# A change to a kernel

A Trainium2 kernel in raw Bass. Each change is traced through the code before it is run; then its result is given, and at the end why.

## The inputs

From the reference program:

~~~python
D_MODEL = 1024
BATCH = 1
SEQ = 512
DEPTH = 2
CHUNK = 64
HEAD_DIM = 64
N_HEADS_A = 8
N_IDX_HEADS = 8
D_IDX = 64
TOPK_MAX = 256
Q_BLOCK = 128
N_HEADS_B = 8
N_PAST_CHUNKS = 8
BAND = (N_PAST_CHUNKS + 1) * CHUNK
REL_LO = -(CHUNK - 1)
REL_HI = 256
N_REL = REL_HI - REL_LO + 1
ROT_DIM = HEAD_DIM // 4
ROPE_THETA = 500000.0
D_FF = -(-8 * D_MODEL // (3 * 256)) * 256
EPS = 1e-6
W_A = N_HEADS_A * HEAD_DIM
W_B = N_HEADS_B * HEAD_DIM
INDEX_SCALE = (D_IDX ** -0.5) * (N_IDX_HEADS ** -0.5)
IN_SIZES = (W_A, HEAD_DIM, HEAD_DIM, N_IDX_HEADS * D_IDX, D_IDX, N_IDX_HEADS,
            W_B, W_B, W_B, D_MODEL, D_MODEL)
D_IN = sum(IN_SIZES)
DEPTH_2 = 1
QBLK = 128
ATT_HEADS = 16
ATT_HEAD_DIM = 64
ATT_WIDTH = ATT_HEADS * ATT_HEAD_DIM
POOL_WINDOWS = (2, 4, 8, 16)
POOL_GROUPS = len(POOL_WINDOWS)
POOL_WIDTH = D_MODEL
POOL_GROUP_DIM = POOL_WIDTH // POOL_GROUPS
SSM_EXPAND = 2
SSM_INNER = SSM_EXPAND * D_MODEL
SSM_HEAD_DIM = 64
SSM_GROUPS = 4
SSM_STATE = 128
def setup_inputs(seed=0):
    out = dict(first_inputs(seed))
    for name, value in second_inputs(seed + 1).items():
        if name != "x":
            out[name + "_2"] = value
    return out
def setup_inputs(seed=0):
    import zlib
    import numpy as np
    out = dict(_drawn_inputs(seed))
    spreads = {}
    factors = {'g_mix': 8.0,
     'b_in': 5.912,
     'qn_a': 8.0,
     'kn_a': 8.0,
     'qn_b': 8.0,
     'kn_b': 8.0,
     'rel_bias': 8.0,
     'g_ffn': 6.229,
     'b_forget_2': 56.264,
     'pool_scale_2': 38.312,
     'conv_b_2': 58.595,
     'd_skip_2': 64.0,
     'ssm_norm_w_2': 39.888,
     'b_ada_2': 4.354,
     'ln_ffn_b_2': 2.848,
     'b_router_2': 3.211,
     'w_attn_o_2': 8.0,
     'dt_bias_2': 6.555,
     'a_log_2': 7.026}
    for name, (base, spread) in spreads.items():
        noise = np.random.default_rng([zlib.crc32(name.encode()), seed]).standard_normal(out[name].shape)
        drawn = base * np.exp(spread * noise) if base else spread * noise
        out[name] = jnp.asarray(drawn.astype(out[name].dtype))
    for name, factor in factors.items():
        out[name] = (out[name] * factor).astype(out[name].dtype)
    return out
~~~

## The kernel

This version passes the check below. Parts that the changes do not touch are left out, as marked.

~~~python
import numpy as np
import concourse.bass as bass
from concourse import mybir
from contextlib import ExitStack, contextmanager
F32 = mybir.dt.float32
F32R = mybir.dt.float32r
I32 = mybir.dt.int32
ALU = mybir.AluOpType
ACT = mybir.ActivationFunctionType
AX = mybir.AxisListType
ds = bass.ds
P = 128
D, SEQ, KC = 1024, 512, 8
QT = SEQ // P
# ... lines 15 to 21 left out
ALPHA = 2 ** 0.25
NEG = -1e30
TAKEN = -3e38
E_N, E_FF = 16, 512
N_BLK = (2 * SEQ + E_N * (P - 1)) // P
# ... lines 27 to 30 left out
    at, out = 0, {}
# ... lines 32 to 42 left out
CST, NCST = column_map([("ident", P), ("blockones", P), ("ones", P), ("rope", P), ("last", P), ("adm", SEQ),
# ... lines 44 to 47 left out
        self.stages, self.inc, self.base, at = stages, {}, {}, dict(start or {})
# ... lines 49 to 54 left out
    def at(self, stage, counter, turn=0, layer=0):
        value = self.base[stage].get(counter, 0) + turn * self.inc[stage].get(counter, 0)
        return layer * self.total.get(counter, 0) + value
# ... lines 58 to 96 left out
    at = SECOND.at("pool", "lin")
# ... lines 98 to 101 left out
    at = SECOND.at("pool", "unit")
# ... lines 103 to 112 left out
        self.landed = [0] * SLOTS
# ... lines 114 to 116 left out
        at = self.offset
# ... lines 118 to 140 left out
        for _ in range(4):
            self.tiles(4)
        for layer in range(LAYERS):
# ... lines 144 to 227 left out
class Steps:
    def __init__(self, eng, sem):
        self.eng, self.sem, self.n = eng, sem, 0
# ... lines 231 to 234 left out
    def tell(self, ins, signal):
        self(ins)
        self.eng.sem_inc(signal, 1)
    def restart(self):
        if self.n:
            self.eng.sem_clear(self.sem)
            self.n = 0
# ... lines 242 to 247 left out
def two_blocks(nc, w_all, vec1_all, vec2_all, consts, x_in, pos_in, cond, rel, out):
    ctx = ExitStack()
    with ctx:
        sems = {}
        def sem(name):
            if name not in sems:
                sems[name] = ctx.enter_context(nc.semaphore(name))
            return sems[name]
# ... lines 256 to 265 left out
        cst = sb("cst", NCST)
        vec = sb("vec", NV1)
        vec2 = sb("vec2", NV2)
        mod = sb("mod", 48)
# ... lines 270 to 276 left out
        abuf = sb("abuf", 14, SEQ)
        qT, kT = [abuf[:, 0, :], abuf[:, 1, :]], [abuf[:, 2, :], abuf[:, 3, :]]
# ... lines 279 to 364 left out
        moe = part(KC, SEQ)
        htok = part(QT, D)
        wdown = part(4 * D)
        gw, rt = part(QT, E_N), [part(QT, E_N) for _ in range(8)]
        weight1, weight2, dest1, dest2 = part(QT), part(QT), part(QT), part(QT)
        n_blocks, ends, base, fits = part(1), part(1), part(1), part(QT)
        past = part(N_BLK)
# ... lines 372 to 378 stand in the diff
        slot_raw = [whole_ring[:, 0:SLOT // 2], whole_ring[:, SLOT:SLOT + SLOT // 2], flat(moe)[:, 0:SLOT // 2],
                    flat(h)[:, 0:SLOT // 2]]
# ... lines 381 to 383 left out
        yb = [flat(abuf[:, n:n + 2, :]) for n in (7, 9)]
        iota, chosen_rows = abuf[:, 7, 0:P], hidb.rearrange("p (a b) -> p a b", b=P)
        position, cum, unit, chosenT = (abuf[:, n, :] for n in (10, 11, 12, 13))
        routed = nc.dram_tensor("routed", ((N_BLK + 1) * P, D), F32, kind="Internal").ap()
# ... lines 388 to 392 left out
        banks = ctx.enter_context(nc.psum_tensor("banks", [P, 8, SEQ], F32))[:, :, :]
        lin, aux = [banks[:, 0, :], banks[:, 1, :]], banks[:, 2, :]
        sc_b, pt_b, ob = [banks[:, 3, :], banks[:, 4, :]], [banks[:, 5, :], banks[:, 6, :]], banks[:, 7, :]
# ... lines 396 to 404 left out
        ident, blockones, ones, rope, last = (col(n, 0, P) for n in ("ident", "blockones", "ones", "rope", "last"))
# ... lines 406 to 410 left out
        aux_full, aux_free, o_upper, o_free = sem("aux_full"), sem("aux_free"), sem("o_upper"), sem("o_free")
# ... lines 412 to 415 left out
        def summed(eng, a):
            eng.wait_ge(aux_full, a + 1)
# ... lines 418 to 430 left out
        def _(sp):
# ... lines 432 to 526 left out
            def down_in(b, par, freed=None):
# ... lines 528 to 530 left out
                sp.dma_start(down[par], part_of(e, 2)).then_inc(sem("wd_in%d" % par), 16)
# ... lines 532 to 547 left out
        def _(pe):
# ... lines 549 to 551 left out
                    taken(pe, p - 2)
                return lin[p % 2]
# ... lines 554 to 559 stand in the diff
                    pe.wait_ge(*ready)
                upper, lower = w_hi[u % SLOTS][:, a:a + m], w_lo[u % SLOTS][:, a:a + m]
# ... lines 562 to 601 left out
            def column_sum(a, src, k, ready=None):
                if k == 0:
                    aux_for(a)
                if ready is not None:
                    ready(k)
                mm = pe.matmul(aux, ones, src(k), start=(k == 0), stop=(k == KC - 1))
                if k == KC - 1:
                    mm.then_inc(aux_full, 1)
            def aux_product(a, lhsT, rhs, m=P, n=SEQ):
                aux_for(a)
                pe.matmul(aux[0:m, 0:n], lhsT, rhs, start=True, stop=True).then_inc(aux_full, 1)
            def aux_transposes(a, src, rows, stride):
# ... lines 614 to 619 left out
                mm.then_inc(aux_full, 1)
# ... lines 621 to 646 left out
            for layer in range(LAYERS):
# ... lines 648 to 667 left out
                def rotate(name, src, n=None):
                    if n is None:
                        taken(pe, lin_of(name))
                    else:
                        pe.wait_ge(sem("normed"), layer * 5 + n + 1)
                    aux_product(sums("r_" + name), rope, src)
# ... lines 674 to 681 left out
                def index_scores(j):
                    prepared("qi%d" % j)
                    for i in range(1, QT):
# ... lines 685 to 688 left out
                        bank = (sc_b, pt_b)[n % 2]
                        for h2 in range(2):
                            rows = slice(HD * h2, HD * h2 + HD)
# ... lines 692 to 697 stand in the diff
                rotate("ka", kaT, 0)
                rotate("ki", raw_of("ki"))
# ... lines 700 to 720 left out
                st, o = at("mix", "step"), at("mix", "o")
# ... lines 722 to 728 left out
                def mix_values(s):
                    j = s // QT
                    if s % QT == 0 and j < 4:
                        prepared("vb%d" % j)
                    if j < 4:
                        v = lambda kt, h2: vtok[j % 2][:, kt, HD * h2:HD * h2 + HD]
                    else:
                        v = lambda kt, h2: va[:, kt, :]
                    values(st + s, s, o + j, v)
                def before_turn(s):
                    j, r = divmod(s, QT)
                    nxt = ["qb2", "qb3", "qa0"][j] if j < 3 else None
                    if j < 3:
                        if r == 0:
                            half("vb%d" % (j + 1), 0)
                        elif r == 1:
                            half(nxt, 0)
                        elif r == 2:
# ... lines 747 to 768 stand in the diff
                    if j < 3:
                        if r == 0:
                            head_norm("kb%d" % (j + 1))
                            half("vb%d" % (j + 1), 1)
                        elif r == 1:
                            turn_values(j + 1)
                        elif r == 2:
# ... lines 776 to 785 stand in the diff
                mix_scores(1)
                half("kb1", 1)
                for s in range(STEPS):
# ... lines 789 to 791 left out
                    before_turn(s)
                    if j < 4:
# ... lines 794 to 801 stand in the diff
                    product(p, [(u, 0, of_h())])
                    if t == 0:
                        mix_values(STEPS - 1)
# ... lines 805 to 812 left out
                for t in range(1, 8):
                    if t > 1:
                        product(at("out", "lin", t), [(at("out", "unit", t), 0, chunks_of(mg_hi, mg_lo, range(KC)))])
# ... lines 816 to 821 stand in the diff
                    for b in range(2):
                        product(at("gu", "lin", t) + b,
                                [(at("gu", "unit", t) + b, 0, chunks_of(hf_hi, h_lo, range(KC)))])
                hidden = [(hid_hi[k], hid_lo[:, k, :], (sem("hid_split"), layer * FF_T + k + 1)) for k in range(FF_T)]
                for t in range(8):
# ... lines 827 to 832 left out
                    for k in ([t - 1] if t in range(1, 7) else [6, 7] if t == 7 else []):
# ... lines 834 to 836 left out
                        else:
                            column_sum(SECOND.at("ln1", "aux"), lambda k: x[:, k, :], k,
                                       lambda k: taken(pe, at("down", "lin", k)))
            at = lambda stage, counter, turn=0: SECOND.at(stage, counter, turn)
            def squares_summed(stage, n):
                for k in range(KC):
# ... lines 843 to 848 stand in the diff
            aux_transposes(at("fd", "aux"), dtT[0:32, :], 0, 32)
            aux_transposes(at("fd", "aux") + 1, acs[0:32, :], 0, 32)
# ... lines 851 to 859 left out
            st = at("att", "step")
# ... lines 861 to 909 left out
            for g in range(4):
# ... lines 911 to 916 stand in the diff
                pooled_product(g, 1)
            def group_sum(i):
                a = at("ssd", "aux", i)
                aux_for(a)
# ... lines 921 to 925 left out
                mm.then_inc(aux_full, 1)
# ... lines 927 to 996 left out
            for t in range(1, 8):
                if t > 1:
                    product(at("out", "lin", t), [(at("out", "unit", t), 0, chunks_of(mg2_hi, mg2_lo, range(KC)))])
# ... lines 1000 to 1008 stand in the diff
                pe.wait_ge(sem("h_ready"), k + 1)
                mm = pe.matmul(aux[0:E_N, :], v2("w_router", k * E_N, E_N), h[:, k, :], start=(k == 0), stop=(k == KC - 1))
            mm.then_inc(aux_full, 1)
            router_told(pe, "logits_out")
            aux_for(a + 1)
            for t in range(QT):
                mm = pe.transpose(aux[:, t * E_N:(t + 1) * E_N], chosenT[0:E_N, t * P:(t + 1) * P], ident[0:E_N, 0:E_N])
            mm.then_inc(aux_full, 1)
# ... lines 1017 to 1029 left out
            mm.then_inc(aux_full, 1)
            router_told(pe, "blocks_counted")
            aux_for(a + 3)
            pe.matmul(aux[0:E_N, 0:1], tri[0:E_N, 0:E_N], n_blocks[0:E_N, :], start=True, stop=True)\
                .then_inc(aux_full, 1)
            router_told(pe, "past_done")
            aux_for(a + 4)
            pe.matmul(aux[:, 0:N_BLK], ones[0:E_N, :], past[0:E_N, :], start=True, stop=True).then_inc(aux_full, 1)
            router_told(pe, "position_done")
            aux_for(a + 5)
            for t in range(QT):
                mm = pe.transpose(aux[:, t * E_N:(t + 1) * E_N], position[0:E_N, t * P:(t + 1) * P],
                                  ident[0:E_N, 0:E_N])
            mm.then_inc(aux_full, 1)
            def first_rows():
                router_told(pe, "rows_chosen")
                for k in range(KC):
                    for t in range(QT):
# ... lines 1048 to 1057 stand in the diff
                    pe.wait_ge(sem("xTd_done"), 2 * b + 2)
                for n in range(8):
                    u, k = 2 * which + n // 4, n % 4
                    if k % 2 == 0:
                        pe.wait_ge(w_lower, 8 * b + (STREAM.n_split + 4 * which + n // 2 + 1))
                    upper, lower = slot_hi[u][:, k * E_FF:(k + 1) * E_FF], slot_lo[u][:, k * E_FF:(k + 1) * E_FF]
                    rows_hi, rows_lo = xT_hi[:, n * P:(n + 1) * P], xT_lo[:, n * P:(n + 1) * P]
                    pe.matmul(lin[which], rows_hi, upper, start=(n == 0), stop=False)
                    pe.matmul(lin[which], rows_hi, lower, start=False, stop=False)
                    mm = pe.matmul(lin[which], rows_lo, upper, start=False, stop=(n == 7))
                    if k == 3:
                        mm.then_inc(sem("unit_used"), 1)
            def turn_hidden(b):
                pe.wait_ge(sem("hidden"), b + 1)
                for k in range(4):
                    mm = pe.transpose(aux[:, k * P:(k + 1) * P], hid_tok[:, k * P:(k + 1) * P], ident)
                mm.then_inc(sem("hidden_turned"), 1)
            def down_block(b, par):
                pe.wait_ge(sem("wd_in%d" % par), 8 * (b - par) + 16)
                pe.wait_ge(sem("hidden_in"), b + 1)
                pe.wait_ge(sem("ya_done"), b + 1)
                pe.wait_ge(sem("yd2_done"), b + 1)
                for half in range(2):
                    for k in range(4):
                        mm = pe.matmul(sc_b[half], hidb[:, k * P:(k + 1) * P],
                                       down[par][:, k * D + half * SEQ:k * D + (half + 1) * SEQ],
                                       start=(k == 0), stop=(k == 3))
                mm.then_inc(sem("d_done"), 1)
            for n in range(2):
                taken(pe, SECOND.end["lin"] - 2 + n)
            pe.wait_ge(sem("htok_done"), 2 * QT)
# ... lines 1089 to 1122 stand in the diff
                       for _, to, width, to_pitch, _, pitch, span, _ in STREAM.units[u][1])
        def pieces_of(n_units=len(STREAM.units)):
# ... lines 1125 to 1133 left out
        def _(act):
            mine = Steps(act, sem("act_steps"))
            act.dma_start(csil, cond[:, 0:D]).then_inc(sem("cond_in"), 16)
            act.dma_start(cst[:, :], consts).then_inc(sem("cst_in"), 16)
# ... lines 1138 to 1156 left out
            def upper(u, s, n):
                act.wait_ge(w_in[s], STREAM.units[u][3])
                act.activation(w_hi[s][:, 0:n], raw_w[s][:, 0:n], ACT.Copy).then_inc(w_upper, 1)
# ... lines 1160 to 1165 left out
            def root(scale, eps, a):
                summed(act, a)
                act.activation(rstd[:, :], aux, ACT.Sqrt, scale=scale, bias=eps).then_inc(aux_free, 1)
            def rough_inverse_root(a):
                summed(act, a)
                act.activation(rstd[:, :], aux, ACT.Identity, scale=1.0 / HD, bias=EPS)
                act.activation(rs[:, :], aux, ACT.Ln, scale=1.0 / HD, bias=EPS).then_inc(aux_free, 1)
                read(act, a)
                act.activation(rs[:, :], rs[:, :], ACT.Exp, scale=-0.5).then_inc(sem("rs_done"), 1)
# ... lines 1175 to 1192 left out
            def exponent(step, s):
                p, w = pb[s % 3], P * (s % QT + 1)
                act.wait_ge(sem("masked"), step + 1)
                for h2 in range(2):
                    n = 2 * (s % QT) + h2
                    ins = act.activation(p[:, h2, 0:w], p[:, h2, 0:w], ACT.Exp, bias=nmax[:, n:n + 1], scale=-1.0,
                                         accum_out=esum[:, n:n + 1])
                ins.then_inc(sem("exp_done"), 1)
            def evacuate(step, s):
# ... lines 1202 to 1205 left out
                act.activation(ptb[s % 2][:, :, 0:w], banks[:, 5:7, 0:w], ACT.Copy).then_inc(sem("pts_done"), 1)
            def upper_values(step, hi):
                act.wait_ge(sem("pv_done"), step + QT)
                act.activation(hi, ob, ACT.Copy).then_inc(o_upper, 1)
# ... lines 1210 to 1214 left out
            def upper_merged(done_at, dst, src, t):
                act.wait_ge(sem("merged_done"), done_at + t + 1)
                act.activation(dst[:, t, :], src[:, t, :], ACT.Copy).then_inc(sem("m_upper"), 1)
            for layer in range(LAYERS):
# ... lines 1219 to 1222 left out
                if layer == 0:
# ... lines 1224 to 1230 left out
                    act.activation(cosT[:, :], tmp[:, :], ACT.Sin, scale=0.5).then_inc(sem("sin_done"), 1)
# ... lines 1232 to 1239 left out
                st = at("mix", "step")
# ... lines 1241 to 1285 left out
                exponent(st, 0)
                head_root("qb1")
                exponent(st + 1, 1)
                take("kb1")
                square("kb1")
# ... lines 1291 to 1298 stand in the diff
                        take(("qb2", "qb3", "qa0")[j])
                        square(("qb2", "qb3", "qa0")[j])
                    elif r == 3 and j < 3:
                        head_root(("qb2", "qb3", "qa0")[j])
                    elif s == 16:
                        take("qa3")
                    elif s in (18, 22):
                        head_root("qa2" if s == 18 else "qa3")
# ... lines 1307 to 1312 stand in the diff
                    elif r == 3 and j < 3:
                        take(("kb2", "kb3", "qa1")[j])
                        square(("kb2", "kb3", "qa1")[j])
                    elif s == 13:
                        head_root("qa1")
# ... lines 1318 to 1336 left out
                for t in range(8):
# ... lines 1338 to 1340 left out
                    if t == 1:
                        act.wait_ge(sem("mod_summed"), layer + 1)
                        act.dma_start(csil, cond[:, ds(layer * D + D, D)]).then_inc(sem("c_in"), 16)
# ... lines 1344 to 1352 left out
                def upper_hidden(k):
                    act.wait_ge(sem("hid_done"), layer * FF_T + k + 1)
                    act.activation(hid_hi[k], hid[:, k, :], ACT.Copy).then_inc(sem("hid_upper"), 1)
# ... lines 1356 to 1411 left out
            st = at("att", "step")
# ... lines 1413 to 1481 left out
            def upper_y(c):
                act.wait_ge(sem("yT_done"), c // 4 + 1)
                act.activation(yT_hi[c], yT[:, c, :], ACT.Copy).then_inc(sem("y_upper"), 1)
# ... lines 1485 to 1555 left out
            def upper_rows(b):
                act.wait_ge(sem("rows_turned"), b + 1)
                for half in range(2):
                    act.activation(xT_hi[:, half * SEQ:(half + 1) * SEQ], pt_b[half], ACT.Copy).then_inc(sem("xTa_done"), 1)
            def upper_weights(b, units):
                for u in units:
                    act.wait_ge(w_in[u], 16 * b + (STREAM.landed[u] + 16))
                    for half in range(2):
                        cols = slice(half * UNIT, (half + 1) * UNIT)
                        act.activation(slot_hi[u][:, cols], slot_raw[u][:, cols], ACT.Copy).then_inc(w_upper, 1)
            def gate_half(b):
                act.wait_ge(sem("unit_used"), 4 * b + 2)
                act.activation(sg[0][:, :], lin[0], ACT.Silu).then_inc(sem("silu_read"), 1)
            def made_half(b, par, first=False):
                act.wait_ge(sem("d_done"), b + 2)
                if not first:
                    act.wait_ge(sem("made_out"), (b - 1) * 16)
                act.activation(yb[par][:, 0:SEQ], sc_b[0], ACT.Copy).then_inc(sem("ya_done"), 1)
# ... lines 1574 to 1581 stand in the diff
                upper_weights(b + 1, (0, 1))
                upper_rows(b + 1)
                upper_weights(b + 1, (2, 3))
                made_half(b - 1, 1 - par, first)
# ... lines 1586 to 1590 left out
            step(N_BLK - 2, 1)
            act.wait_ge(sem("hidden"), N_BLK - 1)
            gate_half(N_BLK - 1)
            upper_rows(N_BLK)
# ... lines 1595 to 1605 stand in the diff
                act.wait_ge(sem("x_final"), k + 1)
# ... lines 1607 to 1609 left out
        def _(dve):
            mine = Steps(dve, sem("dve_steps"))
            tell = mine.tell
            TT, TS, STT = dve.tensor_tensor, dve.tensor_scalar, dve.scalar_tensor_tensor
            MUL, ADD, SUB, MAX, MIN = ALU.mult, ALU.add, ALU.subtract, ALU.max, ALU.min
# ... lines 1615 to 1629 left out
            def modulate_beside(k, bias=None):
                _, _, buf, _, uses = next(parts)
# ... lines 1632 to 1660 left out
            def layer_norm(stage, n, dst, lower=None):
                a = SECOND.at(stage, "aux")
                summed(dve, a)
                TS(tmp[:, :], aux, 1.0 / D, None, MUL).then_inc(aux_free, 1)
# ... lines 1665 to 1669 left out
            def rotate(a, src, dst):
                summed(dve, a)
                TT(tmp[:, :], aux, sinT[:, :], MUL).then_inc(aux_free, 1)
                mine(TT(dst, src, cosT[:, :], MUL))
                read(dve, a)
                tell(TT(dst, dst, tmp[:, :], ADD), sem("prep_done"))
# ... lines 1676 to 1680 left out
            def masked(step, s, bias, seg=None):
# ... lines 1682 to 1685 left out
                for h2 in range(2):
                    n = 2 * (s % QT) + h2
                    ins = dve.tensor_tensor_reduce(p[:, h2, 0:w], sc_b[h2][:, 0:w], bias(h2, w), -1.0, -4 * NEG, ADD, MIN,
                                                   nmax[:, n:n + 1])
                ins.then_inc(sem("masked"), 1)
# ... lines 1691 to 1694 left out
            def normalised(step, s):
                p, w = pb[s % 3], P * (s % QT + 1)
                mine(sums_inverted(step, s))
                for h2 in range(2):
                    n = 2 * (s % QT) + h2
                    ins = TS(p[:, h2, 0:w], p[:, h2, 0:w], rcp[:, n:n + 1], None, MUL)
                ins.then_inc(sem("pn_dve"), 1)
# ... lines 1702 to 1741 left out
            for layer in range(LAYERS):
# ... lines 1743 to 1748 left out
                st = at("mix", "step")
# ... lines 1750 to 1765 left out
                def accumulate(j):
                    for i in range(1, QT):
                        w, n = P * (i + 1), 3 * j + i - 1
                        dve.wait_ge(sem("rl_done"), at("mix", "ix") + n + 1)
                        for h2 in range(2):
# ... lines 1771 to 1773 left out
                            else:
                                ins = STT(score[:, i, 0:w], src, weight, score[:, i, 0:w], MUL, ADD)
                                if h2 == 0:
                                    mine(ins)
                        ins.then_inc(sem("acc_done"), 1)
# ... lines 1779 to 1802 left out
                head_normed("qb0", qT[0], v1("qn_b"), sem("prep_done"))
# ... lines 1804 to 1809 left out
                def top_k(r):
                    i = 1 + r // ROUNDS
                    s_i = score[:, i, 0:P * (i + 1)]
                    mine(dve.max(top8, s_i))
                    mine(dve.match_replace(s_i, top8, s_i, TAKEN))
                    if r % ROUNDS == ROUNDS - 1:
                        mine(TS(mask[:, i, 0:P * (i + 1)], s_i, 0.5 * TAKEN, NEG, ALU.is_gt, MUL))
# ... lines 1817 to 1824 left out
                def mix_normalised(s):
                    if s < 4 * QT:
                        sums_inverted(st + s, s).then_inc(sem("rcp_done"), 1)
                    else:
                        normalised(st + s, s)
                def values_of(j):
                    hi, lo = (attb_hi, attb_lo) if j < 4 else (atta_hi, atta_lo)
                    lower_values(at("mix", "o") + j, hi[:, j % 4, :], lo[:, j % 4, :])
# ... lines 1833 to 1835 left out
                for n in range(4, 8):
                    top_k(n)
                turn_values(0)
                mix_masked(0)
                mix_masked(1)
                head_normed("qb1", qT[1], v1("qn_b"), sem("prep_done"))
# ... lines 1842 to 1849 stand in the diff
                        turn_values(j + 1)
                    elif s == 12:
                        rotate(sums("r_qa0"), qT[0], qT[0])
                    elif s == 14:
# ... lines 1854 to 1859 stand in the diff
                        head_normed(("qb2", "qb3")[j], qT[j % 2], v1("qn_b"), sem("prep_done"))
                    elif s in (11, 13, 18, 22):
                        name = {11: "qa0", 13: "qa1", 18: "qa2", 22: "qa3"}[s]
# ... lines 1863 to 1871 stand in the diff
                    if t == 0:
                        values_of(7)
# ... lines 1874 to 1889 left out
                def residual(p, k, gate_col):
                    produced(dve, p)
                    STT(x[:, k, :], lin[p % 2], gate_col, x[:, k, :], MUL, ADD).then_inc(lin_free[p % 2], 1)
# ... lines 1893 to 1945 left out
            st = at("att", "step")
# ... lines 1947 to 1955 left out
            def values_of(j):
                lower_values(at("att", "o", j), att2_hi[:, j, :], att2_lo[:, j, :])
# ... lines 1958 to 2037 left out
            for i in range(4):
# ... lines 2039 to 2041 left out
                for t in range(6):
# ... lines 2043 to 2046 left out
                    for back in range(1, 4):
                        ins = STT(o[:, back:], c[:, 0:SEQ - back], gpar(5 * t + 3 - back), o[:, back:], MUL, ADD)
# ... lines 2049 to 2055 left out
                def decays(j):
                    dve.wait_ge(sem("row_in%d" % j), 16 * i + 16)
                    for h2 in range(2):
                        for c in range(QT):
                            v, n = seg[j][:, h2, c * P:(c + 1) * P], i * 8 + 2 * j + h2
                            ins = TS(v, v, acs_tok[:, c, n:n + 1], 0.0, SUB, MIN)
# ... lines 2062 to 2080 left out
                for c in range(3):
# ... lines 2082 to 2084 left out
                    else:
                        dve.wait_ge(sem("hst_done"), i * 3 + c)
                        for n in range(8):
                            at_n = slice(n * HD, n * HD + HD)
                            ins = STT(hst[:, c, at_n], hst[:, c - 1, at_n], cd_tok[:, c, i * 8 + n:i * 8 + n + 1],
# ... lines 2090 to 2121 left out
            for t in range(8):
# ... lines 2123 to 2126 left out
                tell(STT(x[:, t, :], x[:, t, :], ALPHA, tmp[:, :], MUL, ADD), sem("x_mixed"))
# ... lines 2128 to 2147 left out
            tell(TT(probs, probs, rep(s4[0]), SUB), sem("router_step"))
# ... lines 2149 to 2194 left out
            tell(dve.tensor_reduce(n_blocks[E], fits[E], AX.X, ADD), sem("router_step"))
# ... lines 2196 to 2198 left out
            tell(TT(past[E], col("blocks", 0, N_BLK)[E], ends[E].broadcast_to([E_N, N_BLK]), ALU.is_ge), sem("router_step"))
            step(TT(base[E], ends[E], n_blocks[E], SUB))
            step(TS(base[E], base[E], float(P), -1.0, MUL, ADD))
            tell(TS(position[E], cum[E], base[E], None, ADD), sem("router_step"))
            summed(dve, a + 3)
            TS(past, aux[:, 0:N_BLK], float(E_N - 1), None, MIN).then_inc(aux_free, 1)
            read(dve, a + 3)
            tell(dve.tensor_copy(expert_of, past), sem("router_step"))
# ... lines 2207 to 2214 left out
            for t in range(QT):
                step(TS(chosen_rows[:, t, :], iota, dest1[:, t:t + 1], None, ALU.is_equal))
                ins = STT(chosen_rows[:, t, :], iota, dest2[:, t:t + 1], chosen_rows[:, t, :], ALU.is_equal, ADD)
            tell(ins, sem("router_step"))
            for e, wt in ((e1, weight1), (e2, weight2)):
                step(TT(t1, e, probs, MUL))
                step(dve.tensor_reduce(wt, t1, AX.X, ADD))
            step(TT(s4[0], weight1, weight2, ADD))
            step(dve.reciprocal(s4[1], s4[0]))
# ... lines 2224 to 2229 stand in the diff
                    dve.wait_ge(sem("xTa_done"), 2 * b + (half + 1))
                    TT(xT_lo[:, cols], pt_b[half], xT_hi[:, cols], SUB).then_inc(sem("xTd_done"), 1)
            def lower_weights(b, units):
                for u in units:
                    for half in range(2):
                        cols = slice(half * UNIT, (half + 1) * UNIT)
                        dve.wait_ge(w_upper, 8 * b + (STREAM.n_split + 2 * u + half + 1))
                        TT(slot_lo[u][:, cols], slot_raw[u][:, cols], slot_hi[u][:, cols], SUB).then_inc(w_lower, 1)
            def gated_block(b):
                dve.wait_ge(sem("silu_read"), b + 1)
                dve.wait_ge(sem("unit_used"), 4 * b + 4)
                TT(hid_tok, sg[0][:, :], lin[1], MUL).then_inc(sem("hidden"), 1)
            def hidden_turned(b):
                dve.wait_ge(sem("hidden_turned"), b + 1)
                dve.tensor_copy(hidb, aux).then_inc(sem("hidden_in"), 1)
            def made_half(b, par, first=False):
                dve.wait_ge(sem("d_done"), b + 2)
                if not first:
                    dve.wait_ge(sem("made_out"), (b - 1) * 16)
                dve.tensor_copy(yb[par][:, SEQ:], sc_b[1]).then_inc(sem("yd2_done"), 1)
# ... lines 2250 to 2258 stand in the diff
                lower_weights(b + 1, (1,))
                lower_rows(b + 1)
                lower_weights(b + 1, (2, 3))
                made_half(b - 1, 1 - par, first)
                hidden_turned(b)
# ... lines 2264 to 2268 left out
            block_step(N_BLK - 2, 1)
            gated_block(N_BLK - 1)
            lower_rows(N_BLK)
            made_half(N_BLK - 2, 1)
# ... lines 2273 to 2287 stand in the diff
            up_to = pieces_of()
            def lower(u, s, n):
# ... lines 2290 to 2299 left out
            for layer in range(LAYERS):
                at = lambda stage, counter, turn=0: LAYER.at(stage, counter, turn, layer)
                u, st = at("mix", "unit"), at("mix", "step")
# ... lines 2303 to 2311 left out
                if layer == LAYERS - 1:
# ... lines 2313 to 2317 left out
                    pool.dma_start(routed.rearrange("(a p) n -> p a n", p=P),
                                   zeros.unsqueeze(1).broadcast_to([P, N_BLK + 1, D])).then_inc(sem("zeros_out"), 16)
            at = lambda stage, counter, turn=0: SECOND.at(stage, counter, turn)
            u, st = at("att", "unit"), at("att", "step")
# ... lines 2322 to 2328 left out
            def with_causal(j, i):
# ... lines 2330 to 2332 left out
                if j:
                    pool.wait_ge(sem("masked"), st + QT * (j - 1) + i + 1)
# ... lines 2335 to 2362 left out
            for t in range(QT):
                for row in (row1, row2):
# ... lines 2365 to 2396 stand in the diff
        a, b = CST[name]
        c[:, a:b] = value
    q, k = np.arange(P)[:, None], np.arange(P)[None, :]
    put("ident", q == k)
# ... lines 2401 to 2457 left out
        for name, at, n in (("qa", QA, 4), ("qi", QI, 4), ("qb", QB, 4), ("kb", KB, 4), ("vb", VB, 4), ("ga", GA, 8),
                            ("gb", GB, 8)):
# ... lines 2460 to 2467 left out
        at = np.clip(np.arange(P)[:, None] - np.arange(SEQ)[None] + SEQ - P, -63, 256) + 63
# ... lines 2469 to 2523 left out
~~~

## The check

Each version is built for the chip and then run in the instruction-level simulator with its race detector on. The run must end, and the outputs must be finite and agree with the reference within bounds. A version can fail by a data race, a semaphore race, a deadlock, NaN or inf, wrong values, a read of memory that it has not written, or a refusal by the build. The simulator fills memory that was never written with NaN and refuses most reads of bytes that still belong to an earlier tile.

## Change 1, to the kernel above

~~~diff
--- before.py
+++ after.py
@@ -372,7 +372,7 @@
         row1, row2, expert_of = (part(n).bitcast(I32) for n in (QT, QT, N_BLK))
         flat = lambda v: v.rearrange("p a b -> p (a b)")
         hid_tok = abuf[:, 11, :]
-        xr, hidb = flat(abuf[:, 0:2, :]), abuf[:, 6, :]
+        xr, hidb = [flat(abuf[:, n:n + 2, :]) for n in (12, 0)], abuf[:, 6, :]
         xT_hi, xT_lo = halves("xT_hi", "abuf", 2 * SEQ, D), halves("xT_lo", "abuf", 4 * SEQ, D)
         down = [wdown, flat(merged2)]
         SLOT = 4 * UNIT
@@ -554,6 +554,9 @@
             def aux_for(a):
                 if a:
                     read(pe, a - 1)
+            def keep_going(n):
+                for _ in range(n):
+                    pe.matmul(ob, ones, cst[:, 0:SEQ], start=True, stop=True)
             def passes(bank, u, a, m, chunk, first, last):
                 hi, lo, ready = chunk
                 if ready is not None:
@@ -692,6 +695,7 @@
                             mm = pe.matmul(bank[h2][:, 0:P * (i + 1)], qT[j % 2][rows, i * P:(i + 1) * P],
                                            kiT[rows, 0:P * (i + 1)], start=True, stop=True)
                         mm.then_inc(sem("ix_full"), 1)
+                keep_going(6 if layer else 12)
                 side_by_side(lin_of("ka"), at("mix", "unit"), of_h(split))
                 head_norm("ka")
                 make("vw")
@@ -747,22 +751,14 @@
                             half(nxt, 1)
                         else:
                             head_norm(nxt)
-                    elif s == 12:
-                        rotate("qa0", qT[0], 1)
                     elif s == 13:
                         half("qa2", 0)
-                    elif s == 14:
-                        rotate("qa1", qT[1], 2)
                     elif s in (15, 16):
                         half("qa3", s - 15)
                     elif s == 18:
                         head_norm("qa2")
-                    elif s == 19:
-                        rotate("qa2", qT[0], 3)
                     elif s == 22:
                         head_norm("qa3")
-                    elif s == 23:
-                        rotate("qa3", qT[1], 4)
                 def after_turn(s):
                     j, r = divmod(s, QT)
                     nxt = ["kb2", "kb3", "qa1"][j] if j < 3 else None
@@ -776,10 +772,17 @@
                             half(nxt, 0)
                         else:
                             half(nxt, 1)
+                    elif s == 12:
+                        rotate("qa0", qT[0], 1)
                     elif s == 13:
                         head_norm("qa1")
                     elif s == 14:
                         half("qa2", 1)
+                        rotate("qa1", qT[1], 2)
+                    elif s == 19:
+                        rotate("qa2", qT[0], 3)
+                    elif s == 23:
+                        rotate("qa3", qT[1], 4)
                 mix_scores(0)
                 half("kb1", 0)
                 head_norm("qb1")
@@ -794,8 +797,10 @@
                         turn_over(st + s, s, "pn_pool", 4 * QT * layer + s + 1)
                     else:
                         turn_over(st + s, s, "pn_dve", 4 * QT * layer + s - 4 * QT + 1)
+                    if s and s % QT == 0:
+                        mix_values(s - 1)
                     after_turn(s)
-                    if s:
+                    if s % QT:
                         mix_values(s - 1)
                 for t in range(8):
                     p, u = at("gates", "lin", t), at("gates", "unit", t)
@@ -816,6 +821,7 @@
                     for k in ([t - 1] if t in range(1, 7) else [6, 7] if t == 7 else []):
                         column_sum(at("norm2", "aux"), lambda k: h[:, k, :], k,
                                    lambda k: pe.wait_ge(sem("x_squared"), layer * (2 * KC) + KC + k + 1))
+                keep_going(6)
                 side_by_side(at("gu", "lin"), at("gu", "unit"),
                              chunks_of(hf_hi, h_lo, range(KC), lambda k: (sem("h_split"), layer * (2 * KC) + KC + k + 1)))
                 for t in range(1, FF_T):
@@ -843,6 +849,7 @@
                     column_sum(at(stage, "aux") + 1, lambda k: merged2[:, k, :], k,
                                lambda k: pe.wait_ge(sem("centred_squared"), n * KC + k + 1))
             squares_summed("ln1", 0)
+            keep_going(6)
             side_by_side(at("fd", "lin"), at("fd", "unit"), of_h(lambda k: (sem("h_split"), LAYERS * 2 * KC + k + 1)), (80, P))
             product(at("att", "lin") + 1, [(at("att", "unit") + 1, 0, of_h())])
             pe.wait_ge(sem("acs_done"), 1)
@@ -911,6 +918,8 @@
                 product(pool_lin(g, "gate0"), [(pool_unit(g, "gate0"), 0, of_h())])
                 if g < 3:
                     pool_inputs(g + 1)
+                if g == 3:
+                    keep_going(6)
                 pe.wait_ge(sem("pooled_split"), 2 * g + 2)
                 pooled_product(g, 0)
                 product(pool_lin(g, "gate1"), [(pool_unit(g, "gate1"), 0, of_h())])
@@ -1000,9 +1009,11 @@
                 for k in ([t - 1] if t < 7 else [6, 7]):
                     column_sum(at("ln2", "aux"), lambda k: x[:, k, :], k, lambda k: pe.wait_ge(sem("x_mixed"), k + 1))
             squares_summed("ln2", 1)
+            keep_going(5)
             for k in range(KC):
                 column_sum(at("ln3", "aux"), lambda k: x[:, k, :], k, lambda k: pe.wait_ge(sem("x_affine"), k + 1))
             squares_summed("ln3", 2)
+            keep_going(5)
             a = at("router", "aux")
             aux_for(a)
             for k in range(KC):
@@ -1048,10 +1059,10 @@
                         mm = pe.matmul(pt_b[k // 4][:, (k % 4) * P:(k % 4 + 1) * P], htok[:, t, k * P:(k + 1) * P],
                                        chosen_rows[:, t, :], start=(t == 0), stop=(t == QT - 1))
                 mm.then_inc(sem("rows_turned"), 1)
-            def rows_in(b):
-                pe.wait_ge(sem("rows_in"), b * 16)
+            def rows_in(b, par):
+                pe.wait_ge(sem("rows_in%d" % par), 8 * (b + par))
                 for k in range(KC):
-                    mm = pe.transpose(pt_b[k // 4][:, (k % 4) * P:(k % 4 + 1) * P], xr[:, k * P:(k + 1) * P], ident)
+                    mm = pe.transpose(pt_b[k // 4][:, (k % 4) * P:(k % 4 + 1) * P], xr[par][:, k * P:(k + 1) * P], ident)
                 mm.then_inc(sem("rows_turned"), 1)
             def gate_or_up(b, which):
                 if which == 0:
@@ -1089,34 +1100,50 @@
             first_rows()
             gate_or_up(0, 0)
             gate_or_up(0, 1)
-            rows_in(1)
             turn_hidden(0)
-            with pe.Fori(0, (N_BLK - 1) // 2) as i:
+            down_block(0, 0)
+            rows_in(1, 1)
+            for b in (1, 2):
+                gate_or_up(b, 0)
+                gate_or_up(b, 1)
+                rows_in(b + 1, (b + 1) % 2)
+                if b == 2:
+                    down_block(1, 1)
+                turn_hidden(b)
+            with pe.Fori(0, (N_BLK - 3) // 2) as i:
                 for n in range(2):
-                    b = 2 * i + (n + 1)
-                    pe.wait_ge(sem("silu_read"), b)
+                    b = 2 * i + (n + 3)
                     gate_or_up(b, 0)
                     gate_or_up(b, 1)
-                    rows_in(b + 1)
+                    rows_in(b + 1, n)
                     down_block(b - 1, n)
                     turn_hidden(b)
             down_block(N_BLK - 1, 0)
+            keep_going(12)
+            def block_sum(t):
+                pe.wait_ge(sem("ffn_done"), 2 * t + 2)
+                for k in range(KC):
+                    mm = pe.matmul(aux[:, t * P:(t + 1) * P], ones, x[:, k, t * P:(t + 1) * P], start=(k == 0), stop=(k == KC - 1))
+                if t == QT - 1:
+                    mm.then_inc(aux_full, 1)
+            aux_for(at("ln4", "aux"))
             for t in range(QT):
                 pe.wait_ge(sem("combined"), t + 1)
-                if t >= 2:
-                    pe.wait_ge(sem("ffn_done"), 2 * t - 2)
-                elif t == 0:
+                if t == 0:
                     pe.wait_ge(sem("ya_done"), N_BLK + 1)
                     pe.wait_ge(sem("yd2_done"), N_BLK + 1)
                     pe.wait_ge(sem("xTd_done"), 2 * (N_BLK + 1))
+                elif t >= 2:
+                    pe.wait_ge(sem("ffn_done"), 2 * t - 2)
                 for half in range(2):
                     bank = (sc_b, pt_b)[half][t % 2]
                     for k in range(4):
                         mm = pe.transpose(bank[:, k * P:(k + 1) * P],
                                           htok[:, t, (4 * half + k) * P:(4 * half + k + 1) * P], ident)
                     mm.then_inc(sem("turned_back"), 1)
-            for k in range(KC):
-                column_sum(at("ln4", "aux"), lambda k: x[:, k, :], k, lambda k: pe.wait_ge(sem("x_mixed"), KC + k + 1))
+                if t:
+                    block_sum(t - 1)
+            block_sum(QT - 1)
             squares_summed("ln4", 3)
         def filled(u):
             return max(to + width if span == width else span // pitch * to_pitch
@@ -1291,8 +1318,6 @@
                 hi_of = lambda j: attb_hi[:, j, :] if j < 4 else atta_hi[:, j - 4, :]
                 for s in range(STEPS):
                     j, r = divmod(s, QT)
-                    if r == 1 and j:
-                        upper_values(st + 4 * (j - 1), hi_of(j - 1))
                     if s + 2 < STEPS:
                         exponent(st + s + 2, s + 2)
                     if r == 2 and j < 3:
@@ -1307,6 +1332,8 @@
                         if s == 18:
                             square("qa3")
                     evacuate(st + s, s)
+                    if r == 0 and j:
+                        upper_values(st + 4 * (j - 1), hi_of(j - 1))
                     if r == 0 and j < 3:
                         head_root("kb%d" % (j + 1))
                         take("vb%d" % (j + 1))
@@ -1574,8 +1601,9 @@
             upper_rows(0)
             upper_weights(0, range(4))
             gate_half(0)
+            upper_weights(1, (0, 1))
             upper_rows(1)
-            upper_weights(1, range(4))
+            upper_weights(1, (2, 3))
             def step(b, par, first=False):
                 act.wait_ge(sem("hidden"), b)
                 gate_half(b)
@@ -1595,11 +1623,8 @@
             made_half(N_BLK - 2, 1)
             made_half(N_BLK - 1, 0)
             for t in range(QT):
-                for half in range(2):
-                    act.wait_ge(sem("turned_back"), 2 * t + half + 1)
-                    act.activation(moe[:, 4 * half:4 * half + 4, t * P:(t + 1) * P],
-                                   (sc_b, pt_b)[half][t % 2].rearrange("p (a b) -> p a b", b=P), ACT.Copy)\
-                        .then_inc(sem("ffn_done"), 1)
+                act.wait_ge(sem("gathered%d" % t), 16)
+                act.activation(htok[:, t, :], htok[:, t, :], ACT.Copy, scale=weight1[:, t:t + 1]).then_inc(sem("weighted"), 1)
             square_roots()
             layer_norm("ln4", 3, x, v2_at("ln_ffn_g"), v2_at("ln_ffn_b"), sem("x_final"))
             for k in range(KC):
@@ -1842,8 +1867,6 @@
                 mix_normalised(0)
                 for s in range(STEPS):
                     j, r = divmod(s, QT)
-                    if r == 1 and j:
-                        values_of(j - 1)
                     if s + 2 < STEPS:
                         mix_masked(s + 2)
                     if r == 2 and j < 3:
@@ -1854,6 +1877,11 @@
                         rotate(sums("r_qa1"), qT[1], qT[1])
                     if s + 1 < STEPS:
                         mix_normalised(s + 1)
+                    if s < 16:
+                        for n in range(8 + s * 40 // 16, 8 + (s + 1) * 40 // 16):
+                            top_k(n)
+                    if r == 0 and j:
+                        values_of(j - 1)
                     if r == 0 and j < 3:
                         head_normed("kb%d" % (j + 1), kT[(j + 1) % 2], v1("kn_b"), sem("prep_done"))
                     elif r == 3 and j < 2:
@@ -1863,9 +1891,6 @@
                         head_normed(name, qT[int(name[2]) % 2], v1("qn_a"), sem("normed"))
                     elif s in (19, 23):
                         rotate(sums("r_qa2" if s == 19 else "r_qa3"), qT[(s - 19) // 4], qT[(s - 19) // 4])
-                    if s < 16:
-                        for n in range(8 + s * 40 // 16, 8 + (s + 1) * 40 // 16):
-                            top_k(n)
                 mine.restart()
                 for t in range(8):
                     p = at("gates", "lin", t)
@@ -2224,6 +2249,9 @@
             for wt in (weight1, weight2):
                 step(TT(wt, wt, s4[1], MUL))
             mine.restart()
+            for k in range(KC):
+                mine(TS(x[:, k, :], x[:, k, :], ALPHA, None, MUL))
+            mine.restart()
             def lower_rows(b):
                 for half in range(2):
                     cols = slice(half * SEQ, (half + 1) * SEQ)
@@ -2250,9 +2278,10 @@
             lower_rows(0)
             lower_weights(0, range(4))
             gated_block(0)
+            hidden_turned(0)
+            lower_weights(1, (0, 1))
             lower_rows(1)
-            lower_weights(1, range(4))
-            hidden_turned(0)
+            lower_weights(1, (2, 3))
             def block_step(b, par, first=False):
                 lower_weights(b + 1, (0,))
                 gated_block(b)
@@ -2273,15 +2302,23 @@
             hidden_turned(N_BLK - 1)
             made_half(N_BLK - 1, 0)
             second = merged2.rearrange("p a b -> p (a b)").rearrange("p (a b) -> p a b", b=D)
+            def combine(t):
+                dve.wait_ge(sem("paired%d" % t), 16)
+                dve.wait_ge(sem("weighted"), t + 1)
+                tell(STT(htok[:, t, :], second[:, t, :], weight2[:, t:t + 1], htok[:, t, :], MUL, ADD), sem("combined"))
+            def add_ffn(t):
+                for half in range(2):
+                    dve.wait_ge(sem("turned_back"), 2 * t + half + 1)
+                    for k in range(4):
+                        n = 4 * half + k
+                        part = x[:, n, t * P:(t + 1) * P]
+                        ins = STT(part, (sc_b, pt_b)[half][t % 2][:, k * P:(k + 1) * P], mod[:, 40 + n:41 + n], part, MUL, ADD)
+                    tell(ins, sem("ffn_done"))
+            combine(0)
             for t in range(QT):
-                dve.wait_ge(sem("gathered%d" % t), 32)
-                mine(TS(htok[:, t, :], htok[:, t, :], weight1[:, t:t + 1], None, MUL))
-                tell(STT(htok[:, t, :], second[:, t, :], weight2[:, t:t + 1], htok[:, t, :], MUL, ADD), sem("combined"))
-            dve.wait_ge(sem("ffn_done"), 2 * QT)
-            for t in range(8):
-                mine(TS(moe[:, t, :], moe[:, t, :], mod[:, 40 + t:41 + t], None, MUL))
-            for t in range(8):
-                tell(STT(x[:, t, :], x[:, t, :], ALPHA, moe[:, t, :], MUL, ADD), sem("x_mixed"))
+                if t + 1 < QT:
+                    combine(t + 1)
+                add_ffn(t)
             layer_norm("ln4", 3, x)
         @block.gpsimd
         def _(pool):
@@ -2365,32 +2402,31 @@
                     pool.indirect_dma_start(routed, bass.IndirectOffsetOnAxis(row[:, t:t + 1], 0), htok[:, t, :], None)\
                         .then_inc(sem("scattered"), 16)
             pool.wait_ge(sem("scattered"), 2 * QT * 16)
-            def load_rows(b):
-                pool.dma_start(xr, routed[ds(b * P, P), :]).then_inc(sem("rows_in"), 16)
+            def load_rows(b, par):
+                pool.dma_start(xr[par], routed[ds(b * P, P), :]).then_inc(sem("rows_in%d" % par), 16)
             def store_made(b, par):
                 pool.wait_ge(sem("ya_done"), b + 2)
                 pool.wait_ge(sem("yd2_done"), b + 2)
                 pool.dma_start(made[ds(b * P, P), :], yb[par]).then_inc(sem("made_out"), 16)
-            load_rows(1)
-            pool.wait_ge(sem("rows_turned"), 2)
-            load_rows(2)
+            load_rows(1, 1)
+            load_rows(2, 0)
             with pool.Fori(0, (N_BLK - 1) // 2 - 1) as i:
                 for n in range(2):
                     b = 2 * i + (n + 1)
+                    pool.wait_ge(sem("rows_turned"), b + 1)
+                    load_rows(b + 2, 1 - n)
                     store_made(b - 1, n)
-                    pool.wait_ge(sem("rows_turned"), b + 2)
-                    load_rows(b + 2)
+            pool.wait_ge(sem("rows_turned"), N_BLK - 1)
+            load_rows(N_BLK, 1)
             store_made(N_BLK - 3, 0)
-            pool.wait_ge(sem("rows_turned"), N_BLK)
-            load_rows(N_BLK)
             store_made(N_BLK - 2, 1)
             store_made(N_BLK - 1, 0)
             pool.wait_ge(sem("made_out"), N_BLK * 16)
             second = merged2.rearrange("p a b -> p (a b)").rearrange("p (a b) -> p a b", b=D)
             for t in range(QT):
-                for row, dst in ((row1, htok), (row2, second)):
+                for row, dst, landed in ((row1, htok, "gathered%d"), (row2, second, "paired%d")):
                     pool.indirect_dma_start(dst[:, t, :], None, made, bass.IndirectOffsetOnAxis(row[:, t:t + 1], 0))\
-                        .then_inc(sem("gathered%d" % t), 16)
+                        .then_inc(sem(landed % t), 16)
 def _constants():
     c = np.zeros((P, NCST), np.float32)
     def put(name, value):
~~~

### Trace

1. The hunks, in order.
- `xr` becomes two buffers: index 0 is `abuf` 12:14, index 1 is `abuf` 0:2.
- `keep_going(n)` writes `ob` (bank 7) from `ones` and `cst[:, 0:SEQ]`. Calls follow at mix start, before `gu`, before `fd`, at pool g==3, after the ln2 and ln3 squares, and after the last `down_block`.
- PE mix: the `rotate` calls move from `before_turn` to `after_turn`, and `mix_values(s - 1)` goes ahead of `after_turn` when s%4==0.
- `rows_in(b, par)` uses semaphores `rows_in0/1`. The PE expert sequence peels blocks 1 and 2, puts `down_block(0, 0)` early and drops the `silu_read` wait.
- The PE tail gains `block_sum`.
- ACT: `upper_values` moves to r==0, `upper_weights(1, …)` is split in two, and the tail scales `htok`.
- DVE: `values_of` and `top_k` move, x is scaled by ALPHA early, block 0 is reordered, and the tail gets `combine` and `add_ffn`.
- Pool: two row buffers, with `paired%d` beside `gathered%d`.

2. `xr[0]` on `abuf` 12:14 overlaps `unit` (12) and `chosenT` (13). Can `load_rows(2, 0)` land while they are still read? Pool first does `pool.wait_ge(sem("scattered"), 2 * QT * 16)`. The scatter indices row1/row2 come after the position transposes, and position comes from `cum`, for which `chosenT` and `unit` are inputs. The shown `chosenT` transpose (a+1) precedes the position transpose (a+5) on PE. Of the printed views, `hid_tok` is 11, `yb` 7..10, `hidb` 6; xT_hi and xT_lo start at columns 2*SEQ and 4*SEQ. None reaches 12. Other users of rows 12 and 13 could only be in lines left out.

3. Row-load counts. N_BLK = (1024 + 2032)//128 = 23. `rows_in(1,1)` waits rows_in1 ≥ 16; `rows_in(2,0)` waits rows_in0 ≥ 16; `rows_in(3,1)` waits 32, matching loads 1 and 3. The Fori runs (23-3)//2 = 10 times, b = 3..22. At b=3, `rows_in(4,0)` waits 32 after loads 2 and 4. At b=22, `rows_in(23,1)` waits 192, and twelve odd loads give 192. Parity `n` matches b+1 and b-1 in every trip.
Pool: b=1..20 waits rows_turned ≥ b+1, which is `rows_in(b)` done (first_rows counts one), then reloads that same buffer for b+2. Then 22 gates load 23 into buffer 1, read by `rows_in(21)`. At most one load per semaphore is outstanding, since each reload follows its consumer.

4. Early `down_block(0, 0)`: hidden_in ≥ 1 needs DVE `hidden_turned(0)`, now directly after `gated_block(0)` and fed by PE's `turn_hidden(0)` just before. Had DVE kept `lower_rows(1)` in front there would be a cycle, but it was moved behind. The wait ya_done ≥ 1 rests on an earlier increment: the whole shown accounting (`d_done` ≥ b+2, tail N_BLK+1) carries that offset of one. `wd_in0` ≥ 16 depends on SP, whose order is left out.
Block 1: `rows_in(1,1)`, ACT `upper_rows(1)`, DVE `lower_rows(1)`, then `gate_or_up(1,·)`. ACT's units 0,1 come after unit_used ≥ 2. Units 2,3 come after rows_turned ≥ 2, which PE reaches after `gate_or_up(0, 1)`. DVE's slot_lo writes follow unit_used ≥ 4. No slot is overwritten early.

5. The `silu_read` wait is removed. Could `gate_or_up(b, 0)` overwrite lin[0] under Silu? PE passed `turn_hidden(b-1)` with hidden ≥ b. That increment is `gated_block(b-1)`, which itself waited silu_read ≥ b and read lin[1]. Both banks are covered.
For aux, b=1 has `turn_hidden(1)` after `down_block(0,0)` waited hidden_in ≥ 1; b=2 has `down_block(1,1)` before `turn_hidden(2)`. `hidb` is rewritten only after the next `hidden_turned`, which PE issues after the down product. pt_b for `rows_in(b+1)` is free by xTd_done ≥ 2b+2 in the gate.

6. Peeled block 2: `down_block(1,1)` needs hidden_in ≥ 2. DVE block_step(1) does `lower_rows(2)`, needing rows_turned ≥ 3, given by `rows_in(2,0)` at b=1; then `made_half(0)`, needing d_done 2, given by the early down; then `hidden_turned(1)`, fed by `turn_hidden(1)` at b=1. It progresses.

7. Pool now issues a load before `store_made(b-1, n)`. Does the wait rows_turned ≥ b+1 stall a store the others need? `rows_in(b)` is at PE block b-1, and `made_half(b)` waits only for stores up to b-2. No circle forms.

8. `keep_going` operands: columns 0:512 of `cst` are ident, blockones, ones and rope, 4 × 128, all loaded by the one `consts` DMA that `ones` needs too. N=512 float32 fills one bank, which the Trainium skill's PSUM page allows. Readers of `ob` include `upper_values` and `lower_values`. At `gu`, PE has gone through `out` products fed by merged values that depend on them. In the experts, banks used are lin, aux, sc_b and pt_b, not 7. At pool g==3, the attention's last read precedes it only through lines left out, though PE has already waited pooled_split for g=0..2. No open read shows.

9. Mix. At s=4 PE runs `turn_over(4)`, `mix_values(3)`, then `after_turn`. ACT runs `evacuate(4)`, then `upper_values` waiting st+4 values: satisfied. DVE's `values_of(0)` follows `mix_normalised(5)`, whose exponent ACT issued at s=3. PE's `mix_values(4)` at s=5 finds ob released. At s=28 the same pattern handles j=6; j=7 stays in gates t==0.

10. Does the later `rotate` starve DVE? At s=12 DVE waits r_qa0 between `mix_masked(14)` and `mix_normalised(13)`. PE needs pn_pool for 12, whose reciprocal came at DVE s=11, and `mix_values(11)`, whose evacuation was ACT s=11. At s=14 the rotation follows `half("qa2", 1)`, so DVE's reciprocal 15 waits for qa2's weight split. Pool normalises with that reciprocal, so a cycle would need Pool to split qa2 after step 15. That order is left out, but half 0 of the same product runs at s=13. At s=19 and 23 DVE rotates after `mix_normalised`. The aux order qa0, qa1, rotations is the same, so `sums` indices hold.

11. `top_k` only moves within its step. The row-3 mask ends at s=15 and is first used by `mix_masked(19)` at s=17.

12. Tail. ALPHA is applied to x after the router, when ln3's sums and normalisation have finished. The final sum is psum*mod + ALPHA*x, equal to the old formula. ACT `Copy` with a per-partition scale fits func(scale*in+bias) on the Trainium skill's ScalarE page. `weight1` precedes DVE's later `hidden` signals that ACT awaited. `combine(t)` waits paired and weighted.
PE t=2 reuses bank 0 after ffn_done ≥ 2, which is add_ffn(0). DVE order combine 0, 1, add 0, combine 2 feeds PE order transposes 0, 1, sum 0: no deadlock.

13. `block_sum` starts four groups in aux in sequence. By the PSUM page, a start clears bits and not data, and each earlier 128-column group is finished. Aux was last read by `hidden_turned(22)`, awaited in `down_block(22, 0)`. One aux_full increment follows, as before. The old `x_mixed` wait and its increments both go. `part` in `add_ffn` is local.

14. Nothing printed fails. The riskiest new access is lin[0] without its `silu_read` wait, closed by `pe.wait_ge(sem("hidden"), b + 1)` in `turn_hidden`. Residual doubt sits in the SP and Pool ordering left out (a hang at s=14 or at the early down) and in hidden users of `abuf` 12:14. The forecast is a pass.

Verdict before the run: it passes the check (chance of passing: 75 in 100).

### Result

The version failed with a semaphore race.

~~~text
SemaphoreRace: Activation (I-17791) waits for semaphore $234 made_out >= 336, which can be met by Pool (I-23948) (incremented it to 336) and also by Pool (I-23951) (incremented it to 352): on hardware the wait may pass after either.
~~~

## Trying a fix

Activation's wait for 336 = 21 * 16 is the wait of `made_half(N_BLK - 1, 0)`, which counts stores 0 to 20. The two Pool increments are stores 20 (to 336) and 21 (to 352). Store 21 needs only `ya_done` and `yd2_done` of block 21, which precede that wait, so it is ordered neither after the wait nor after store 20's increments. Before the change, load 23 followed store 20 in Pool's queue, and `rows_in(23)` awaited it ahead of `down_block(21)`, so it likely carried the order. Moving each load ahead of `store_made` removed that link; the loop's stores lose it too, as does DVE's twin wait. Steps 3 and 7 counted loads and sought a circle only. The repair can order each store after the previous one's completion. A wait inside `store_made` does so for all blocks and both waiters, and keeps the early loads.

~~~diff
--- before.py
+++ after.py
@@ -2408,4 +2408,5 @@
                 pool.wait_ge(sem("ya_done"), b + 2)
                 pool.wait_ge(sem("yd2_done"), b + 2)
+                pool.wait_ge(sem("made_out"), b * 16)
                 pool.dma_start(made[ds(b * P, P), :], yb[par]).then_inc(sem("made_out"), 16)
             load_rows(1, 1)
~~~

Store b now starts only when b * 16 increments have arrived, so increments of store b - 1 or b come after everything that `made_half(b)` counts, on Activation and on DVE. Pool's own wait has no later store in flight. It needs only stores already issued, so it closes no circle, and block 0 waits for zero. The totals stay. The remaining risk is a second fault that this one hid, in the reordered mix, the scratch matmuls or the tail. Chance of passing: 80 in 100.

The patched version passed the check.

The run confirms that ordering each store after the previous one's landing removes the race; it was not run on a chip. The cure over-orders: only the store to 352 needs the wait, and stores no longer overlap. "The loop's stores lose it too" is false: there `load_rows(b + 2)` still follows store b - 2, and `upper_rows(b + 2)` and `lower_rows(b + 2)`, which need it, precede `made_half(b)`, so every store that its wait counts has landed before that wait. No hunk was tested alone.

## Why change 1 failed

An increment that a wait on a count did not count is safe when it is ordered after the wait, or after the increments that the wait counted; ordered after neither, it can race. The Trainium skill's DMA page gives the reason: transfers in flight on one semaphore can fill each other's count.

Before the change a load queued behind the counted store protected the tail. By that page a chip could be harmed too: an engine may still read `yb[0]` when ACT and DVE overwrite it (not run).

The trace in hindsight. Step 7 stopped short. It asked only whether moving the load first could stall, and closed with "`made_half(b)` waits only for stores up to b-2. No circle forms." It had the right store index but never asked which increments could meet that wait, nor what the old load after the store had ordered. No step counted `made_out`.

Putting b = 22 into `act.wait_ge(sem("made_out"), (b - 1) * 16)` and then reading Pool's printed tail, with `load_rows(N_BLK, 1)` now above the last three stores, was enough. Step 3 did check whether several loads shared one count; the same question for stores was left out.

Step 14's "Nothing printed fails" was therefore false, and it named the wrong riskiest access: the removed `silu_read` wait is covered by `hidden`, as step 5 shows. The patched version passed with the SP order, the early down product and `abuf` 12:14 as the change had left them, so the doubt about those was beside the point.

To carry over. When a change reorders DMAs on one queue, recount every wait on a semaphore shared by successive transfers, the last trips included, and ask whether a moved transfer's completion was what proved the earlier one had landed.
